# A change to a kernel

A Trainium2 kernel in raw Bass. Each change is traced through the code before it is run; then its result is given, and at the end why.

## The inputs

From the reference program:

~~~python
D_MODEL = 1024
BATCH = 1
SEQ = 1024
DEPTH = 1
DEC_BATCH = 8
DEC_SEQ = 8
PAST_LEN = 256
PAGE_SIZE = 128
CONV_WIDTH = D_MODEL // 2
SB_HEADS = 8
SB_HEAD_DIM = 64
SB_WIDTH = SB_HEADS * SB_HEAD_DIM
KSIZE = 3
D_FF = 2816
PLE_DIM = 256
Q_BLOCK = 128
EPS = 1e-6
SB_BIAS_INIT = -6.0
IN_SIZES = [CONV_WIDTH] * 3 + [SB_WIDTH] * 3 + [D_MODEL] * 2
N_IN = sum(IN_SIZES)
IN_SPLITS = np.cumsum(IN_SIZES)[:-1].tolist()
kernel_name = "gated_shortconv_stickbreaking_convffn_decode_step"
_drawn_inputs = setup_inputs
def setup_inputs(seed: int = 0) -> dict:
    key = jax.random.key(seed)
    ks = iter(jax.random.split(key, 40))
    f32 = jnp.float32
    n_pages = PAST_LEN // PAGE_SIZE
    n_used = DEC_BATCH * n_pages
    n_pool = n_used + n_used // 4
    def nrm(shape, scale=1.0):
        return jax.random.normal(next(ks), shape, f32) * scale
    def gain(shape):
        return 1.0 + 0.05 * jax.random.normal(next(ks), shape, f32)
    x_prompt = nrm((BATCH, SEQ, D_MODEL))
    x_sample = nrm((DEC_BATCH, DEC_SEQ, D_MODEL))
    cache_k = nrm((DEPTH, n_pool, PAGE_SIZE, SB_HEADS, SB_HEAD_DIM))
    cache_v = nrm((DEPTH, n_pool, PAGE_SIZE, SB_HEADS, SB_HEAD_DIM))
    state_conv = nrm((DEPTH, DEC_BATCH, KSIZE - 1, CONV_WIDTH))
    state_ffn_conv = nrm((DEPTH, DEC_BATCH, KSIZE - 1, 2 * D_FF))
    page_table = jax.random.permutation(next(ks), n_pool)[:n_used].reshape(DEC_BATCH, n_pages).astype(jnp.int32)
    p_prompt = nrm((DEPTH, BATCH, SEQ, PLE_DIM))
    p_sample = nrm((DEPTH, DEC_BATCH, DEC_SEQ, PLE_DIM))
    return {
        "x_prompt": x_prompt, "x_sample": x_sample,
        "cache_k": cache_k, "cache_v": cache_v,
        "state_conv": state_conv, "state_ffn_conv": state_ffn_conv,
        "page_table": page_table, "p_prompt": p_prompt, "p_sample": p_sample,
        "g_pre_mix": gain((DEPTH, D_MODEL)),
        "w_in": nrm((DEPTH, D_MODEL, N_IN), D_MODEL ** -0.5),
        "w_conv_a": nrm((DEPTH, KSIZE, CONV_WIDTH), KSIZE ** -0.5),
        "w_a": nrm((DEPTH, CONV_WIDTH, D_MODEL), CONV_WIDTH ** -0.5),
        "w_b": nrm((DEPTH, SB_WIDTH, D_MODEL), SB_WIDTH ** -0.5),
        "sb_bias": SB_BIAS_INIT + nrm((DEPTH, SB_HEADS), 0.1),
        "w_o": nrm((DEPTH, D_MODEL, D_MODEL), D_MODEL ** -0.5),
        "g_post_mix": gain((DEPTH, D_MODEL)),
        "g_pre_ffn": gain((DEPTH, D_MODEL)),
        "w_up": nrm((DEPTH, D_MODEL, 2 * D_FF), D_MODEL ** -0.5),
        "w_conv_f": nrm((DEPTH, KSIZE, 2 * D_FF), KSIZE ** -0.5),
        "b_conv_f": nrm((DEPTH, 2 * D_FF), 0.01),
        "w_down": nrm((DEPTH, D_FF, D_MODEL), D_FF ** -0.5),
        "g_post_ffn": gain((DEPTH, D_MODEL)),
        "w_ple": nrm((DEPTH, PLE_DIM, D_MODEL), PLE_DIM ** -0.5),
        "g_ple_gate": gain((DEPTH, D_MODEL)),
        "w_ple_gate": nrm((DEPTH, D_MODEL, D_MODEL), D_MODEL ** -0.5),
        "g_post_ple": gain((DEPTH, D_MODEL)),
    }
def setup_inputs(seed=0):
    import zlib
    import numpy as np
    out = dict(_drawn_inputs(seed))
    spreads = {}
    factors = {'sb_bias': 8.0, 'b_conv_f': 7.739, 'g_ple_gate': 5.719}
    for name, (base, spread) in spreads.items():
        noise = np.random.default_rng([zlib.crc32(name.encode()), seed]).standard_normal(out[name].shape)
        drawn = base * np.exp(spread * noise) if base else spread * noise
        out[name] = __import__('jax').numpy.asarray(drawn.astype(out[name].dtype))
    for name, factor in factors.items():
        out[name] = (out[name] * factor).astype(out[name].dtype)
    return out
~~~

## The kernel

This version passes the check below. Parts that the changes do not touch are left out, as marked.

~~~python
from contextlib import ExitStack, contextmanager
import concourse.bass as bass
from concourse import mybir
F32 = mybir.dt.float32
F32R = mybir.dt.float32r
I32 = mybir.dt.int32
ALU = mybir.AluOpType
ACT = mybir.ActivationFunctionType
ds = bass.ds
P = 128
D = 1024
KD = D // P
# ... lines 13 to 15 left out
TOK = SEQ + NS
GROUPS = [(0, 384), (384, 384), (768, 320)]
NG = 3
BLK = SEQ // P
CW = 512
NC4 = CW // P
# ... lines 22 to 30 left out
GAINS = ["g_pre_mix", "g_post_mix", "g_pre_ffn", "g_post_ffn", "g_ple_gate", "g_post_ple"]
STEPS = [(h, qh, kb) for h in range(2) for qh in range(2) for kb in range(4 * qh + 3, -1, -1)]
# ... lines 33 to 43 left out
def step_shape(s):
    if s == SAMPLE:
        return 0, 384, True, True, True
    h, qh, kb = STEPS[s]
    q0 = max(kb * P, qh * 512)
# ... lines 49 to 55 stand in the diff
        n += gap + k
        ends.append(n)
# ... lines 58 to 63 stand in the diff
    def __init__(self):
        self.base, self.turn = 0, None
    def at(self, d=0):
        v = self.base + d
        return v if self.turn is None else v + self.turn
    def step(self, k=1):
        self.base += k
        return self.at()
# ... lines 72 to 74 left out
        before = {c: c.base for c in adds}
# ... lines 76 to 82 left out
        c.base = before[c] + n * per
def build(nc, inp, out, gate_spill):
    with ExitStack() as ctx:
# ... lines 86 to 89 left out
        def at(name, shape, offset, dt=F32):
            size = 4
            for x in shape[1:]:
                size *= x
            assert BASE + offset + size <= TOP, (name, offset + size)
            return nc.alloc_sbuf_tensor_at(name, shape, dt, offset=BASE + offset)
# ... lines 96 to 131 left out
        ident = a.take("ident", [P, P])
        ones = a.take("ones", [P, P])
# ... lines 134 to 139 left out
        gains = a.take("gains", [P, 6 * KD])
        bias = a.take("bias", [P, 8])
# ... lines 142 to 146 left out
        ss = a.take("ss", [P, TOK])
# ... lines 148 to 153 left out
        gnat = a.take("gnat", [6 * KD, P])
        brow = a.take("brow", [1, 8])
# ... lines 156 to 188 left out
        a = Region(NORM + 2 * TOK * 4, RTOP)
        pl, ph = a.take("pl", [P, 2, TOK], F32R), a.take("ph", [P, 2, TOK], F32R)
        def f(t):
# ... lines 192 to 197 stand in the diff
        x_in = [sem(f"x_in{g}") for g in range(NG)]
        const_in = sem("const_in")
# ... lines 200 to 213 left out
        g_ss = sem("g_ss")
# ... lines 215 to 220 left out
        a_sq = sem("a_sq")
# ... lines 222 to 231 left out
        d_unit = sem("d_unit")
        d_r = sem("d_r")
        d_ms = sem("d_ms")
# ... lines 235 to 240 left out
        d_xlo = sem("d_xlo")
# ... lines 242 to 247 left out
        p_unit = sem("p_unit")
        p_m = sem("p_m")
        p_sum = sem("p_sum")
# ... lines 251 to 286 left out
        def part(t, g):
            o, w = GROUPS[g]
            return t[..., o:o + w]
# ... lines 290 to 299 left out
        def _(sp):
            def hold(sem_, value):
                sp.wait_ge(sem_, value)
                sp.sem_inc(sp_held, 1)
            job = Count()
            def load(parts):
                if job.base >= 2:
                    hold(d_lo, job.at(-1))
                s = job.base % 2
                for dst, src in parts(raw[s]):
                    sp.dma_start(dst, src).then_inc(raw_in[s], 16)
                job.step()
            def tall(w, col):
                def parts(r):
                    r = r[:, :].rearrange("p (k n) -> p k n", n=P)
                    return [(r[:, 4 * i:4 * i + 4, :], w[:, 4 * i:4 * i + 4, ds(col, P)]) for i in range(2)]
                return parts
# ... lines 317 to 319 left out
                    return [(r[:, i:i + 1, :], w[:, ds(k + i, 1), col:col + 512]) for i in range(2)]
                return parts
# ... lines 322 to 338 stand in the diff
            miscn.base = 2
            def rows_in(c):
                sp.dma_start(cwr[0:2 * NB, :], st_c[:, ds(c * P, P)]).then_inc(cwr_in, 16)
                sp.dma_start(cwr[2 * NB:2 * NB + 3, :], wc[:, ds(c * P, P)]).then_inc(cwr_in, 16)
            def cached(c, q, dst, src, done):
                for i in range(4):
                    e = 4 * q + i
                    pg, b = 1 - e // NB, e % NB
                    page = sp.value_load(pgt[0:1, b * PAGES + pg:b * PAGES + pg + 1], min_val=0, max_val=NPOOL - 1)
                    sp.dma_start(dst(q, i), src[ds(page, 1), :, ds(c * P, P)].rearrange("o p d -> p (o d)")).then_inc(done, 16)
# ... lines 349 to 352 left out
            def gate_out(c, n, back=0):
                half, sub = (n - 6) // 2, (n - 6) % 2
                for g in range(NG):
                    o, w = GROUPS[g]
                    hold(d_unit, unitn.at(3 * n + g + 1 - back))
# ... lines 358 to 364 stand in the diff
                keys(c, 2)
                load(in_job(c, 3))
                hold(p_m, miscn.at(3))
                keys(c, 3)
                for n in range(4, NIN):
                    load(in_job(c, n))
# ... lines 371 to 376 left out
                    if n == 7 and not last:
                        hold(p_m, miscn.at(11))
# ... lines 379 to 381 left out
                if not last:
                    load(in_job(c + 1, 0))
                    gate_out(c, NIN - 2)
                    load(in_job(c + 1, 1))
# ... lines 386 to 388 left out
                unitn.step(3 * NIN)
# ... lines 390 to 412 left out
            def gates(m, s):
                for h in range(2):
                    sp.dma_start(gat[2 * s + h][:, :], gate_spill[ds(h * KD + m, 1), :, :].rearrange("o p t -> p (o t)")).then_inc(gat_in[s], 16)
# ... lines 416 to 427 left out
            sp.dma_start(xn2[:, :, :], xp).then_inc(x2_in, 16)
            sp.dma_start(xn2s[:, :], xsm).then_inc(x2_in, 16)
# ... lines 430 to 432 left out
            def up_rows(t, misc):
                if misc is not None:
                    hold(p_m, misc)
                for h in range(2):
                    col = ds(t * P + h * FF, P)
                    sp.dma_start(fr[0:16, h, :], st_f[:, col]).then_inc(cwr_in, 16)
                    sp.dma_start(fr[16:19, h, :], wf[:, col]).then_inc(cwr_in, 16)
                    sp.dma_start(fr[19:20, h, :], inp["b_conv_f"][:, col]).then_inc(cwr_in, 16)
# ... lines 441 to 460 left out
            sp.dma_start(pn[:, 0:BLK, :], pp).then_inc(p_in, 16)
            sp.dma_start(pn[0:NS, BLK, :], psm).then_inc(p_in, 16)
# ... lines 463 to 476 left out
        def _(pool):
# ... lines 478 to 503 left out
            sqn = Count()
            def fold(gain):
# ... lines 506 to 510 left out
                else:
                    r = raw[s][:, :].rearrange("p (k n) -> p k n", n=P)
                    gv = gains[:, gain * KD:(gain + 1) * KD].unsqueeze(2).to_broadcast([P, KD, P])
                    g.tensor_tensor(r, r, gv, ALU.mult).then_inc(g_fold, 1)
                job.step()
            def add_square(gr):
                k = sqn.base
                if k:
                    pool.wait_ge(g_ss, gsn.at())
                gsn.step()
                pool.wait_ge(a_sq, sqn.step())
                w = GROUPS[gr][1]
                g.tensor_tensor(part(ss[:, :], gr), part(ss[:, :], gr), sq[k % 2][:, 0:w], ALU.add).then_inc(g_ss, 1)
            def clear_sums():
                then(g.memset(ss[:, :], 0.0))
            gsn = Count()
            clear_sums()
# ... lines 528 to 536 stand in the diff
            for n in range(NIN - 2):
                fold(0)
            with loop(pool, 4, {job: 2, rawn[0]: 32, rawn[1]: 32}):
# ... lines 540 to 544 left out
            clear_sums()
            with loop(pool, 3, {job: 2, rawn[0]: 32, rawn[1]: 32, sqn: 6, gsn: 6}):
                for s in range(2):
                    for gr in range(NG):
                        add_square(gr)
                    fold(None)
            for s in range(2):
                for gr in range(NG):
                    add_square(gr)
# ... lines 554 to 563 left out
            pool.wait_ge(a_sq, sqn.at())
# ... lines 565 to 579 left out
            pool.wait_ge(p_unit, ENDS[LAST_UP])
# ... lines 581 to 594 left out
            for i, (gr, k) in enumerate(order):
                low(gr, k)
                sqn.step()
# ... lines 598 to 600 left out
            clear_sums()
            with loop(pool, 3, {job: 2, rawn[0]: 32, rawn[1]: 32, sqn: 6, gsn: 6}):
                for s in range(2):
                    fold(4)
                    for gr in range(NG):
                        add_square(gr)
            for s in range(2):
                for gr in range(NG):
                    add_square(gr)
# ... lines 610 to 612 left out
        @block.scalar
        def _(act):
            s_ = nc.scalar
            me = Count()
            job, unit, sqn, mis, rtn = Count(), Count(), Count(), Count(), Count()
            gsn, smn, msn = Count(), Count(), Count()
            xhn = Count()
            def then(ins):
                ins.then_inc(a_self, 1)
                act.wait_ge(a_self, me.step())
            fld = Count()
            def ends(j):
                if fld.turn is None:
                    return ENDS[j]
                n, per = turn_jobs
                return ENDS[j + n] - per + fld.turn
            def whi():
                s = job.base % 2
                act.wait_ge(g_fold, job.at(1))
                if job.base >= 2:
                    act.wait_ge(p_unit, ends(job.base - 2))
                s_.activation(wh[s][:, :], raw[s][:, :], ACT.Copy).then_inc(a_hi, 1)
                job.step()
            pmn = Count()
            def evac(ops, done=None):
                b = mb_[mis.base % 2]
                mis.step()
                if done is None:
                    act.wait_ge(p_m, pmn.step())
                else:
                    act.wait_ge(p_av, done)
                for i, (dst, src) in enumerate(ops(b)):
                    ins = s_.activation(dst, src, ACT.Copy)
                ins.then_inc(a_m, 1)
            def square(src, gr):
                k = sqn.base
                if gsn.base >= 2:
                    act.wait_ge(g_ss, gsn.at(-1))
                gsn.step()
# ... lines 652 to 658 stand in the diff
                k = sqn.base
                sqn.step()
                s_.activation(sq[k % 2][:, 0:GROUPS[gr][1]], src, ACT.Square).then_inc(a_sq, 1)
            def rsqrt(summed=False):
                for gr in range(NG):
                    if summed:
                        act.wait_ge(d_ms, msn.step())
                    else:
                        act.wait_ge(d_unit, unit.step())
                    then(s_.activation(part(rt[:, :], gr), part(ms[:, :], gr), ACT.Ln))
                    s_.activation(part(rt[:, :], gr), part(rt[:, :], gr), ACT.Exp, scale=-0.5).then_inc(a_rt, 1)
# ... lines 670 to 685 stand in the diff
                evac(lambda b: [(cwt[:, :], b[:, 0:19])])
                whi()
                evac(lambda b: [(pkT[:, 0:512], b[:, :])])
                whi()
                for q in range(1, 4):
                    evac(lambda b: [(pkT[:, q * 512:(q + 1) * 512], b[:, :])])
                whi()
                def natural(kind, g):
# ... lines 694 to 705 left out
                    evac(ops)
                    act.wait_ge(a_m, mis.at())
# ... lines 708 to 719 left out
                for n in range(SLOTS):
# ... lines 721 to 737 left out
                    if n < NSTEP:
# ... lines 739 to 746 left out
                        s_.activation(t, t, ACT.Ln, bias=1.0).then_inc(a_ln, 1)
# ... lines 748 to 751 left out
                    if n >= 3 and step_shape(n - 3)[4]:
# ... lines 753 to 761 left out
                        else:
                            h, qh, _ = STEPS[s]
# ... lines 764 to 773 left out
                act.wait_ge(a_m, mis.at())
                act.dma_start(cp_o[:, ds(c * P, P)], sot[0:2, 0, :]).then_inc(so_out, 16)
                evac(lambda b: [(sot[:, 1, :], b[0:2 * NB, 0:P])])
                act.wait_ge(a_m, mis.at())
# ... lines 778 to 785 left out
            act.wait_ge(p_unit, ENDS[39])
            act.wait_ge(d_unit, ENDS[39])
# ... lines 788 to 798 left out
            def merge_hi(m):
                for gr in range(NG):
                    act.wait_ge(d_x, mrg.step())
                    s_.activation(part(bh[:, ds(m, 1), :].rearrange("p o t -> p (o t)"), gr), ma[gr][:, 0:GROUPS[gr][1]],
# ... lines 803 to 805 left out
            with loop(act, 4, {fld: 12, job: 2, mrg: 6, xhn: 6, gn[0]: 32, gn[1]: 32}) as t:
                for s in range(2):
                    whi()
# ... lines 809 to 812 left out
            def squares(m):
                for gr in range(NG):
# ... lines 815 to 820 stand in the diff
                for s in range(2):
                    whi()
                    squares(t * 2 + s)
                fld.step(6)
            rsqrt()
            dxn = Count()
            dxn.base = 8 * NG
            def update(done, n):
                for gr in range(NG):
                    for k in range(KD):
# ... lines 831 to 833 left out
                        square_summed(part(y[:, k, :], gr), gr, gr * KD + k)
                smn.step(24)
            update(d_unit, unit)
            rsqrt(True)
            cgn, acn = Count(), Count()
            def rows(pr):
                evac(lambda b: [(fw[pr][:, :, :], b[:, 0:40].rearrange("p (h n) -> p h n", h=2))])
# ... lines 841 to 847 left out
            def states(t):
                act.wait_ge(so_out, soo.at())
                evac(lambda b: [(fsot[:, :, :], b[0:18, 0:2 * P].rearrange("r (h n) -> r h n", h=2))])
                act.wait_ge(a_m, mis.at())
# ... lines 852 to 855 left out
            def ffn(t, first):
# ... lines 857 to 862 left out
                if not first:
                    whi()
                    whi()
                    act.wait_ge(p_unit, unit.at(30))
# ... lines 867 to 884 left out
            act.wait_ge(p_sum, smn.at())
            u0 = unit.base
            def squares_of(m):
                for gr in range(NG):
                    act.wait_ge(d_unit, u0 + NG * m + gr + 1)
# ... lines 890 to 895 left out
            for i in range(2 * NG):
                act.wait_ge(p_unit, unit.step())
                gr, k = i // 2, i % 2
                s_.activation(part(ph[:, k, :], gr), ub[(unit.base - 1) % 3][:, 0:GROUPS[gr][1]], ACT.Copy).then_inc(a_xhi, 1)
# ... lines 900 to 913 left out
            def gate(m):
                for gr in range(NG):
                    act.wait_ge(d_unit, unit.step())
# ... lines 917 to 920 left out
            act.wait_ge(p_sum, smn.at())
# ... lines 922 to 933 left out
            for i in range(NG * KD):
# ... lines 935 to 937 left out
                act.wait_ge(p_unit, unit.step())
                b = ub[(unit.base - 1) % 3][:, 0:384].rearrange("p (b n) -> p b n", n=P)
# ... lines 940 to 952 left out
        def _(dve):
# ... lines 954 to 959 left out
            def wlo():
                s = job.base % 2
                dve.wait_ge(a_hi, job.step())
                v.tensor_tensor(wl[s][:, :], raw[s][:, :], f(wh[s][:, :]), ALU.subtract).then_inc(d_lo, 1)
# ... lines 964 to 970 stand in the diff
                else:
                    dve.wait_ge(p_sum, summed + KD * (gr + 1))
                    v.tensor_scalar(part(ms[:, :], gr), banks[3 + gr][:, 0:GROUPS[gr][1]], 1.0 / D, EPS, ALU.mult, ALU.add).then_inc(d_ms, 1)
                    msn.step()
            def newton(gr, summed=None):
                if summed is None:
                    dve.wait_ge(d_unit, unit.at())
                else:
                    dve.wait_ge(d_ms, msn.at())
                dve.wait_ge(a_rt, rtn.step())
                r0, m, r = (part(x[:, :], gr) for x in (rt, ms, rs))
                t = tmp[gr % 2][:, 0:GROUPS[gr][1]]
# ... lines 983 to 985 left out
            def rstat(summed=None):
                for gr in range(NG):
                    mean(gr, summed)
                for gr in range(NG):
                    newton(gr, summed)
                dve.wait_ge(d_r, rtn.at())
            dve.wait_ge(g_const, 2)
# ... lines 993 to 1005 stand in the diff
                v.tensor_tensor(dst, b, part(rs[:, :], gr), ALU.mult).then_inc(d_unit, 1)
            def conv(src, dsts, w, bcol, done):
                views = [(lambda j: src[:, j:j + SEQ], dsts[0]),
                         (lambda j: src[:, US:UW].rearrange("p (b t) -> p b t", t=NT + 2)[:, :, j:j + NT], dsts[1])]
                for j in range(3):
                    for i, (xv, d) in enumerate(views):
                        if j == 0 and bcol is None:
                            ins = v.tensor_scalar(d, xv(0), w[0], None, ALU.mult)
                        elif j == 0:
# ... lines 1015 to 1019 left out
                        elif i == 1:
# ... lines 1021 to 1024 left out
            def pair(c):
                v.tensor_copy(bias2[:, 0:2], bias[:, ds(c * 2, 2)])
                then(v.tensor_scalar(bias2[:, 2:4], bias[:, ds(c * 2, 2)], 1 / SCALE, None, ALU.mult))
# ... lines 1028 to 1034 left out
                dve.wait_ge(d_unit, unit.at())
# ... lines 1036 to 1043 left out
                dve.wait_ge(p_m, pm.at(5))
# ... lines 1045 to 1048 left out
                dve.wait_ge(a_m, mis.at(1))
                v.tensor_copy(us[:, :, 0:2], cwt[:, 0:16].rearrange("p (b t) -> p b t", t=2))
                taps = []
                def fill(i):
# ... lines 1053 to 1058 left out
                    if kind == 0:
                        for j, (d, cols) in enumerate(padded(uc, gr)):
                            ins = v.tensor_tensor(d, like(b[:, cols], d), like(part(rs[:, :], gr)[:, cols], d), ALU.mult)
                        ins.then_inc(d_unit, 1)
                    elif kind == 1:
                        scaled(tm1[:, 0:w], b, gr)
                        dve.wait_ge(d_unit, unit.at())
                        for d, cols in padded(uc, gr):
                            then(v.tensor_tensor(d, like(tm1[:, 0:w][:, cols], d), d, ALU.mult))
                        if gr == 2:
                            cc = cout[:, ds(c, 1), :].rearrange("p o t -> p (o t)")
                            wts = [cwt[:, 16 + j:17 + j] for j in range(3)]
                            dve.wait_ge(p_m, pm.at(0))
# ... lines 1072 to 1074 left out
                    elif kind == 2:
                        scaled(tm1[:, 0:w], b, gr)
                        dve.wait_ge(d_unit, unit.at())
# ... lines 1078 to 1123 left out
            for src, hi, lo in ((cout, ch, cl), (oT, oh, ol)):
                for k in range(NC4):
                    dve.wait_ge(a_xhi, xhn.step())
                    v.tensor_tensor(lo[:, k, :], src[:, k, :], f(hi[:, k, :]), ALU.subtract).then_inc(d_xlo, 1)
            sg, mg = Count(), Count()
            def merge(m, s):
# ... lines 1130 to 1132 left out
                for gr in range(NG):
                    b = bank(gr)
                    v.tensor_tensor(ma[gr][:, 0:GROUPS[gr][1]], b, part(gat[2 * s][:, :], gr), ALU.mult).then_inc(d_unit, 1)
                dve.wait_ge(a_sig, sg.at(2))
                sg.step(2)
                for gr in range(NG):
                    w = GROUPS[gr][1]
                    b = bank(gr)
                    v.tensor_tensor(mb[gr][:, 0:w], b, part(gat[2 * s + 1][:, :], gr), ALU.mult).then_inc(d_unit, 1)
                    dve.wait_ge(d_unit, unit.at())
                    v.tensor_tensor(ma[gr][:, 0:w], ma[gr][:, 0:w], mb[gr][:, 0:w], ALU.add).then_inc(d_x, 1)
                for gr in range(NG):
                    dve.wait_ge(a_xhi, xhn.step())
                    hi = part(bh[:, ds(m, 1), :].rearrange("p o t -> p (o t)"), gr)
                    lo = part(bl[:, ds(m, 1), :].rearrange("p o t -> p (o t)"), gr)
                    v.tensor_tensor(lo, ma[gr][:, 0:GROUPS[gr][1]], f(hi), ALU.subtract).then_inc(d_mrg, 1)
# ... lines 1149 to 1152 left out
            def plain(m):
                for gr in range(NG):
                    b = bank(gr)
                    v.tensor_copy(part(y[:, ds(m, 1), :].rearrange("p o t -> p (o t)"), gr), b).then_inc(d_unit, 1)
# ... lines 1157 to 1161 left out
            def normed(gain, gr, k):
                yy = part(y[:, k, :], gr)
                col = gain * KD + k
                v.scalar_tensor_tensor(out=yy, in0=yy, scalar=gains[:, col:col + 1], in1=part(rs[:, :], gr),
# ... lines 1166 to 1183 left out
                dve.wait_ge(d_t, tn.at(0 if i == len(order) else -1))
            def add_turned(gr, k):
                yy = part(y[:, k, :], gr)
# ... lines 1187 to 1193 stand in the diff
            pmf = Count()
            pmf.base = 2 + NC4 * PM_ITER
            fln, gln, acn = Count(), Count(), Count()
            dve.wait_ge(g_acc0, 1)
            def states_in(pr, back):
                dve.wait_ge(a_m, mf.at(back))
                for h, u in enumerate((ug, uv)):
# ... lines 1201 to 1203 left out
            def into(u):
                for gr in range(NG):
# ... lines 1206 to 1208 left out
                    ins.then_inc(d_unit, 1)
                dve.wait_ge(d_unit, unit.at())
# ... lines 1211 to 1218 left out
            def states_out(back):
                dve.wait_ge(p_m, pmf.at(back))
# ... lines 1221 to 1229 left out
            def act_lo(k):
                dve.wait_ge(a_xhi, xhn.step())
                v.tensor_tensor(fl[:, k, :], cg[:, :], f(fh[:, k, :]), ALU.subtract).then_inc(d_xlo, 1)
            def down_unit(m, gr):
                b = bank(gr)
                yy = part(y[:, m, :], gr)
                v.tensor_tensor(yy, yy, b, ALU.add).then_inc(d_unit, 1)
# ... lines 1237 to 1274 left out
            for half in range(2):
                wlo()
# ... lines 1277 to 1281 left out
            for i in range(6):
# ... lines 1283 to 1285 left out
                v.tensor_tensor(part(pl[:, k, :], gr), b, part(f(ph[:, k, :]), gr), ALU.subtract).then_inc(d_unit, 1)
# ... lines 1287 to 1291 left out
            for m in range(KD):
                if m % 4 == 0:
                    wlo()
                for gr in range(NG):
                    if m >= KD // 2:
                        next(res)
# ... lines 1298 to 1304 stand in the diff
                for gr in range(NG):
                    w = GROUPS[gr][1]
# ... lines 1307 to 1311 left out
            with loop(dve, 3, {job: 2, unit: 6, sgn: 6}) as t:
                for s in range(2):
                    wlo()
                    gate(t * 2 + s)
            wlo()
# ... lines 1317 to 1325 left out
            for _ in residual(5, low_added, add_high):
                pass
        @block.tensor
        def _(pe):
            t_ = nc.tensor
# ... lines 1331 to 1340 stand in the diff
                for i, (h, l, xhi, xlo) in enumerate(terms):
                    t_.matmul(b, h, xhi, start=(i == 0), stop=False)
                    t_.matmul(b, h, xlo, start=False, stop=False)
                    ins = t_.matmul(b, l, xhi, start=False, stop=(i == n - 1))
                ins.then_inc(p_unit, 1)
# ... lines 1346 to 1348 left out
            def tall(s, k):
                return wh[s][:, k * P:(k + 1) * P], wl[s][:, k * P:(k + 1) * P]
            def tile(gr, s, hi, lo, ks=range(KD), k0=0):
                products(gr, [(*tall(s, k), part(hi[:, k - k0, :], gr), part(lo[:, k - k0, :], gr)) for k in ks])
# ... lines 1353 to 1361 stand in the diff
                pe.wait_ge(a_sq, sqn.step())
                t_.matmul(banks[3 + gr][:, 0:GROUPS[gr][1]], ones[:, :], sq[j % 2][:, 0:GROUPS[gr][1]],
                          start=(k == 0), stop=(k == KD - 1), skip_group_check=True).then_inc(p_sum, 1)
            def misc():
                pe.wait_ge(a_m, mis.at(-1))
                b = mb_[mis.base % 2]
# ... lines 1368 to 1377 stand in the diff
                b = free_bank()
                for j, bl_ in enumerate(group_blocks(gr)):
                    if bl_ < BLK:
                        ins = turned(b[:, j * P:(j + 1) * P], nat[:, bl_, k * P:(k + 1) * P])
# ... lines 1382 to 1393 stand in the diff
                u0 = unit.base
                b = misc()
                pe.wait_ge(cwr_in, cwn.step(32))
                pe.sem_inc(pe_held, 1)
                turned(b[:, 0:19], cwr[:, :], 19).then_inc(p_m, 1)
                def past(q):
# ... lines 1400 to 1403 left out
                    ins.then_inc(p_m, 1)
                def new_rows(src, u, gr):
                    pe.wait_ge(d_unit, unit.at(u + gr + 1 - (unit.base - u0)))
                    b = misc()
                    for j, bl_ in enumerate(group_blocks(gr)):
                        w = block_rows(bl_)
                        ins = turned(b[0:w, j * P:(j + 1) * P], src[:, bl_ * P:bl_ * P + w])
                    ins.then_inc(p_m, 1)
# ... lines 1412 to 1425 left out
                def scores(s):
                    o, w, dg, first, last = step_shape(s)
# ... lines 1428 to 1448 left out
                def within(s):
                    o, w, dg, first, last = step_shape(s)
# ... lines 1451 to 1453 left out
                    if s < SAMPLE:
                        both(pb_[:, o:o + w], tri, s, 0, w, first).then_inc(p_tri, 1)
# ... lines 1456 to 1462 left out
                def rest(s):
                    o, w, dg, first, last = step_shape(s)
                    pe.wait_ge(d_sub, att.at(s + 1))
                    both(pb_[:, o:o + w], comp, s, 0, w, False).then_inc(p_comp, 1)
                def values(s):
                    o, w, dg, first, last = step_shape(s)
# ... lines 1469 to 1483 left out
                def piece(i, k):
# ... lines 1485 to 1493 left out
                    if k == KD - 1:
                        ins.then_inc(p_unit, 1)
# ... lines 1496 to 1512 left out
                turned(misc()[0:2, 0:P], so[:, 0:2]).then_inc(p_m, 1)
                turned(misc()[0:2 * NB, 0:P], so[:, 2:18]).then_inc(p_m, 1)
            with loop(pe, NC4, {job: NIN, unit: 3 * NIN, mis: M_ITER, att: NSTEP, cmp: len(COMPS), cwn: 32,
                                pkn[0]: 128, pkn[1]: 128, pvn: 256, son: 1, qn: 1}):
                pair()
# ... lines 1518 to 1527 stand in the diff
                for s in range(2):
                    branches(s)
            pe.wait_ge(d_mrg, 8 * NG)
            with loop(pe, 4, {job: 2, unit: 6}):
                for s in range(2):
                    begin_job()
# ... lines 1534 to 1540 stand in the diff
            for i in range(NG * KD + 2):
                if i < NG * KD:
                    x_turned(i // KD, i % KD, xn2, xn2s)
                if i >= 2:
                    summed(i - 2)
            xlo = Count()
            xlo.base = 2 * NC4
# ... lines 1548 to 1553 left out
            def rows_turned():
# ... lines 1555 to 1559 left out
                ins.then_inc(p_m, 1)
            def states_turned():
# ... lines 1562 to 1565 left out
                ins.then_inc(p_m, 1)
# ... lines 1567 to 1576 left out
            def ffn(first):
                up(not first, first)
                if not first:
                    pe.wait_ge(d_xlo, xlo.at())
# ... lines 1581 to 1588 left out
            pe.wait_ge(d_xlo, xlo.at())
# ... lines 1590 to 1595 left out
            pe.wait_ge(d_unit, unit.at())
            ssn.step(24)
            sqn.base += KD * NG
            for half in range(2):
                begin_job()
                if half:
                    stat()
                for m in range(4):
                    for gr in range(NG):
                        products(gr, [(wh[half][:, k * 512 + m * P:k * 512 + (m + 1) * P], wl[half][:, k * 512 + m * P:k * 512 + (m + 1) * P],
                                       part(ph[:, k, :], gr), part(pl[:, k, :], gr)) for k in range(2)])
                        if half and NG * m + gr >= 2:
                            summed(NG * m + gr - 2)
            for i in range(NG * KD // 2 - 2, NG * KD):
                summed(i)
            pe.wait_ge(g_lo, 2 * KD * NG)
            with loop(pe, 4, {job: 2, unit: 6}):
                for s in range(2):
                    begin_job()
# ... lines 1615 to 1621 stand in the diff
                for k in range(KD):
                    i = gr * KD + k
                    if i >= 3:
                        pe.wait_ge(a_nat, i - 2)
                        b = ub[unit.base % 3]
                        unit.step()
                    else:
                        b = free_bank()
                    pe.wait_ge(d_x, dx + i + 1)
                    for j, bl_ in enumerate(group_blocks(gr)):
                        w = block_rows(bl_)
                        ins = turned(b[0:w, j * P:(j + 1) * P], y[:, k, bl_ * P:bl_ * P + w])
                    ins.then_inc(p_unit, 1)
# ... lines 1635 to 1637 left out
_INS = ["x_prompt", "x_sample", "cache_k", "cache_v", "state_conv", "state_ffn_conv", "page_table", "p_prompt",
        "p_sample", "g_pre_mix", "w_in", "w_conv_a", "w_a", "w_b", "sb_bias", "w_o", "g_post_mix", "g_pre_ffn",
# ... lines 1640 to 1645 left out
def kernel(**inputs):
# ... lines 1647 to 1650 left out
    arrays, inp, out = {}, {}, {}
    for name in _INS:
        arrays[f"in_{name}"] = np.ascontiguousarray(inputs[name])
        inp[name] = nc.dram_tensor(f"in_{name}", arrays[f"in_{name}"].shape, mybir.dt.from_np(arrays[f"in_{name}"].dtype),
# ... lines 1655 to 1661 left out
~~~

## The check

Each version is built for the chip and then run in the instruction-level simulator with its race detector on. The run must end, and the outputs must be finite and agree with the reference within bounds. A version can fail by a data race, a semaphore race, a deadlock, NaN or inf, wrong values, a read of memory that it has not written, or a refusal by the build. The simulator fills memory that was never written with NaN and refuses most reads of bytes that still belong to an earlier tile.

## Change 1, to the kernel above

~~~diff
--- before.py
+++ after.py
@@ -49,7 +49,7 @@
     return q0 - qh * 512, qh * 512 + 512 - q0, kb >= 4 * qh, kb == 4 * qh + 3, kb == 0
 COMPS = [s for s in range(NSTEP) if not step_shape(s)[4]]
 def job_ends():
-    n, ends = 27, []
+    n, ends = KD * NG, []
     for units in ([3] * 40 + [6] * 8 + [3] * 8 + [(27, 3)] + [3] * 3 + [3, 3, 12, 12, 3, 3] * 10 + [12] * 2
                   + [(6, 12), (3, 12)] + [3] * 8):
         gap, k = units if isinstance(units, tuple) else (0, units)
@@ -58,6 +58,7 @@
     return ends
 ENDS = job_ends()
 LAST_UP = NC4 * 10 + 8 + 8 + 4 + 60 - 1
+WIDE0, WIDE1 = ENDS[NC4 * 10 + 16] - 3, ENDS[LAST_UP + 2]
 XHI1 = 2 * NC4 + KD * NG
 XHI2 = XHI1 + KD * NG + NFF + 2 * NG
 class Count:
@@ -192,6 +193,8 @@
             return t.bitcast(F32)
         banks = [nc.alloc_psum_tensor(f"bank{i}", [P, 512], F32) for i in range(8)]
         ub = banks[0:3]
+        def unit_bank(u):
+            return banks[(u - WIDE0) % 6] if WIDE0 <= u < WIDE1 else ub[u % 3]
         sb_ = banks[3:5]
         pb_ = banks[5]
         mb_ = banks[6:8]
@@ -322,17 +325,17 @@
             def in_job(c, n):
                 start, stride = IN_COLS[n]
                 return tall(w_in, c * stride + start)
-            for i, n in enumerate(GAINS):
-                sp.dma_start(gnat[i * KD:(i + 1) * KD, :], inp[n].rearrange("l (k p) -> (l k) p", p=P)).then_inc(const_in, 16)
-            sp.dma_start(brow[:, :], inp["sb_bias"]).then_inc(const_in, 16)
             for g in range(NG):
                 bs = [b for b in group_blocks(g) if b < BLK]
                 sp.dma_start(xn[:, bs[0]:bs[-1] + 1, :], xp[:, bs[0]:bs[-1] + 1, :]).then_inc(x_in[g], 16)
                 if g == NG - 1:
                     sp.dma_start(xn[0:NS, BLK, :], xsm).then_inc(x_in[g], 16)
                 if g == 0:
+                    for i, n in enumerate(GAINS):
+                        sp.dma_start(gnat[i * KD:(i + 1) * KD, :], inp[n].rearrange("l (k p) -> (l k) p", p=P)).then_inc(const_in, 16)
+                    sp.dma_start(brow[:, :], inp["sb_bias"]).then_inc(const_in, 16)
                     load(in_job(0, 0))
-                    load(in_job(0, 1))
+            load(in_job(0, 1))
             sp.dma_start(pgt[:, :], inp["page_table"].rearrange("b g -> (b g)").rearrange("(o n) -> o n", o=1)).then_inc(page_in, 16)
             hold(page_in, 16)
             miscn, avn = Count(), Count()
@@ -358,7 +361,7 @@
                     sp.dma_start(gate_spill[ds(half * KD + sub + 2 * c, 1), :, o:o + w].rearrange("o p t -> p (o t)"),
                                  stg[g][:, 0:w]).then_inc(stg_out[g], 16)
             unitn = Count()
-            unitn.base = 27
+            unitn.base = KD * NG
             def pair(c, last):
                 load(in_job(c, 2))
                 hold(p_m, miscn.at(2))
@@ -528,9 +531,7 @@
             pool.wait_ge(a_m, 1)
             fold(0)
             fold(0)
-            for gr in range(NG):
-                for k in range(KD):
-                    add_square(gr)
+            sqn.step(KD * NG)
             with loop(pool, NC4 - 1, {job: NIN, rawn[0]: 16 * NIN, rawn[1]: 16 * NIN}):
                 for n in range(NIN):
                     fold(0)
@@ -652,7 +653,7 @@
                 sqn.step()
                 s_.activation(sq[k % 2][:, 0:GROUPS[gr][1]], src, ACT.Square).then_inc(a_sq, 1)
             def square_summed(src, gr, i):
-                if i == 0:
+                if i == 0 and gsn.base:
                     act.wait_ge(g_ss, gsn.at())
                 if i >= 2:
                     act.wait_ge(p_sum, smn.at(i - 1))
@@ -670,16 +671,19 @@
             def tables(name):
                 s_.preload_act_table_set(name)
             tables("natural_log_exp_and_others")
-            evac(lambda b: [(gains[:, :], b[:, 0:6 * KD])])
-            evac(lambda b: [(bias[:, :], b[:, 0:8])])
-            whi()
             for gr in range(NG):
                 for k in range(KD):
                     act.wait_ge(p_unit, unit.step())
                     b = ub[(unit.base - 1) % 3][:, 0:GROUPS[gr][1]]
                     s_.activation(part(xh[:, k, :], gr), b, ACT.Copy)
-                    square(b, gr)
-            rsqrt()
+                    square_summed(b, gr, gr * KD + k)
+                if gr == 0:
+                    evac(lambda b: [(gains[:, :], b[:, 0:6 * KD])])
+                    evac(lambda b: [(bias[:, :], b[:, 0:8])])
+                if gr == 1:
+                    whi()
+            smn.step(KD * NG)
+            rsqrt(True)
             stn = [Count() for _ in range(NG)]
             vno, soo, att = Count(), Count(), Count()
             def pair(c, it):
@@ -815,6 +819,7 @@
                     act.wait_ge(d_unit, unit.step())
                     square(part(y[:, ds(m, 1), :].rearrange("p o t -> p (o t)"), gr), gr)
             tables("natural_log_exp_and_others")
+            act.wait_ge(p_sum, smn.at())
             act.wait_ge(d_mrg, 8 * NG)
             turn_jobs = (2, 6)
             with loop(act, 4, {fld: 6, job: 2, unit: 6, sqn: 6, gsn: 6}) as t:
@@ -964,7 +969,7 @@
             def bank(gr):
                 u = unit.base
                 dve.wait_ge(p_unit, unit.step())
-                return ub[u % 3][:, 0:GROUPS[gr][1]]
+                return unit_bank(u)[:, 0:GROUPS[gr][1]]
             def mean(gr, summed=None):
                 if summed is None:
                     v.tensor_scalar(part(ms[:, :], gr), bank(gr), 1.0 / D, EPS, ALU.mult, ALU.add).then_inc(d_unit, 1)
@@ -993,13 +998,13 @@
             v.tensor_copy(tri[:, :], trif[:, :])
             v.tensor_copy(comp[:, :], compf[:, :])
             v.tensor_copy(full[:, :], ones[:, :]).then_inc(d_const, 1)
-            wlo()
             for gr in range(NG):
                 for k in range(KD):
                     b = bank(gr)
                     dve.wait_ge(a_sq, unit.at())
                     v.tensor_tensor(part(xl[:, k, :], gr), b, part(f(xh[:, k, :]), gr), ALU.subtract).then_inc(d_unit, 1)
-            rstat()
+            wlo()
+            rstat(0)
             pm, mis, att, stn, son = Count(), Count(), Count(), [Count() for _ in range(NG)], Count()
             cmp = Count()
             def scaled(dst, b, gr):
@@ -1187,7 +1192,7 @@
                 v.tensor_tensor(yy, yy, bank(gr), ALU.add).then_inc(d_unit, 1)
             for _ in residual(1, last_normed, add_turned):
                 pass
-            rstat(0)
+            rstat(KD * NG)
             xhn.base += KD * NG
             mf = Count()
             mf.base = 2 + NC4 * M_ITER
@@ -1298,7 +1303,7 @@
                     v.tensor_copy(part(ple[:, m, :], gr), bank(gr)).then_inc(d_unit, 1)
             for _ in res:
                 pass
-            rstat(24)
+            rstat(2 * KD * NG)
             en, sgn = Count(), Count()
             sgn.base = 16
             def gate(m):
@@ -1331,10 +1336,18 @@
             job, unit, mis, att, cmp = Count(), Count(), Count(), Count(), Count()
             def free_bank():
                 u = unit.base
-                if u >= 3:
+                if WIDE0 <= u < WIDE0 + 6:
+                    pe.wait_ge(d_unit, WIDE0)
+                    if u == WIDE0 + 3:
+                        pe.wait_ge(d_ms, 2 * NG)
+                elif WIDE0 <= u < WIDE1:
+                    pe.wait_ge(d_unit, unit.at(-5))
+                elif WIDE1 <= u < WIDE1 + 3:
+                    pe.wait_ge(d_unit, WIDE1)
+                elif u >= 3:
                     pe.wait_ge(d_unit, unit.at(-2))
                 unit.step()
-                return ub[u % 3]
+                return unit_bank(u)
             def products(gr, terms, last_of_job=False):
                 b = free_bank()[:, 0:GROUPS[gr][1]]
                 n = len(terms)
@@ -1353,9 +1366,9 @@
             def stat():
                 for gr in range(NG):
                     b = free_bank()[:, 0:GROUPS[gr][1]]
-                    pe.wait_ge(g_ss, ssn.base - (8 * (NG - 1 - gr) if ssg[0] else 0))
+                    pe.wait_ge(g_ss, ssn.base)
                     t_.matmul(b, ones[:, :], part(ss[:, :], gr), start=True, stop=True).then_inc(p_unit, 1)
-            ssn, ssg, sqn = Count(), [True], Count()
+            ssn, sqn = Count(), Count()
             def summed(i):
                 gr, k = i // KD, i % KD
                 j = sqn.base
@@ -1368,10 +1381,6 @@
                 mis.step()
                 return b
             pe.wait_ge(g_const, 2)
-            pe.wait_ge(const_in, 16 * 7)
-            t_.transpose(mb_[0][:, 0:6 * KD], gnat[:, :], ident[0:6 * KD, 0:6 * KD]).then_inc(p_m, 1)
-            t_.matmul(mb_[1][:, 0:8], ones[0:1, :], brow[:, :], start=True, stop=True).then_inc(p_m, 1)
-            mis.base = 2
             def turned(b, src, rows=P):
                 return t_.transpose(b, src, ident[0:rows, 0:rows])
             def x_turned(gr, k, nat, smp):
@@ -1382,12 +1391,19 @@
                     else:
                         ins = turned(b[:, j * P:j * P + NS], smp[:, k * P:(k + 1) * P], NS)
                 ins.then_inc(p_unit, 1)
-            for gr in range(NG):
-                pe.wait_ge(x_in[gr], 32 if gr == 2 else 16)
-                for k in range(KD):
+            for i in range(NG * KD + 2):
+                gr, k = i // KD, i % KD
+                if i < NG * KD:
+                    if k == 0:
+                        pe.wait_ge(x_in[gr], 32 if gr == 2 else 16)
                     x_turned(gr, k, xn, xn[0:NS, BLK, :])
-            ssn.step(24)
-            stat()
+                if i >= 2:
+                    summed(i - 2)
+                if i == KD:
+                    pe.wait_ge(const_in, 16 * 7)
+                    t_.transpose(mb_[0][:, 0:6 * KD], gnat[:, :], ident[0:6 * KD, 0:6 * KD]).then_inc(p_m, 1)
+                    t_.matmul(mb_[1][:, 0:8], ones[0:1, :], brow[:, :], start=True, stop=True).then_inc(p_m, 1)
+                    mis.base = 2
             pe.wait_ge(d_const, 1)
             cwn, pkn, pvn, son, qn = Count(), [Count(), Count()], Count(), Count(), Count()
             def pair():
@@ -1518,10 +1534,21 @@
             def branches(s, first=False):
                 begin_job()
                 for i, (hi, lo) in enumerate(((ch, cl), (oh, ol))):
-                    if first:
-                        pe.wait_ge(d_xlo, NC4 * (i + 1))
-                    for gr in range(NG):
-                        tile(gr, s, hi, lo, range(NC4 * i, NC4 * (i + 1)), NC4 * i)
+                    if not first:
+                        for gr in range(NG):
+                            tile(gr, s, hi, lo, range(NC4 * i, NC4 * (i + 1)), NC4 * i)
+                        continue
+                    bs = [free_bank()[:, 0:GROUPS[gr][1]] for gr in range(NG)]
+                    for k in range(NC4):
+                        h, l = tall(s, NC4 * i + k)
+                        pe.wait_ge(d_xlo, NC4 * i + k + 1)
+                        for gr, b in enumerate(bs):
+                            xhi, xlo = part(hi[:, k, :], gr), part(lo[:, k, :], gr)
+                            t_.matmul(b, h, xhi, start=(k == 0), stop=False, skip_group_check=True)
+                            t_.matmul(b, h, xlo, start=False, stop=False, skip_group_check=True)
+                            ins = t_.matmul(b, l, xhi, start=False, stop=(k == NC4 - 1), skip_group_check=True)
+                            if k == NC4 - 1:
+                                ins.then_inc(p_unit, 1)
             branches(0, True)
             branches(1)
             with loop(pe, 3, {job: 2, unit: 12}):
@@ -1534,7 +1561,6 @@
                     for gr in range(NG):
                         tile(gr, s, bh, bl)
             ssn.step(24)
-            ssg[0] = False
             stat()
             sqn.base = 2 * KD * NG
             pe.wait_ge(x2_in, 32)
@@ -1615,7 +1641,6 @@
                     for gr in range(NG):
                         tile(gr, s, bh, bl)
             ssn.step(24)
-            ssg[0] = False
             stat()
             dx = 2 * KD * NG
             for gr in range(NG):
~~~

### Trace

1. Diff hunks in order.
- `job_ends` starts at 24 instead of 27. `WIDE0`, `WIDE1` and `unit_bank` are new and put units on banks 0-5 inside a range.
- SP: the `gnat`/`brow` loads move behind the first x load, and `load(in_job(0, 1))` moves after all x loads. `unitn.base` is 24.
- Pool: the 24 first `add_square` calls become `sqn.step(24)`.
- ACT: `square_summed` skips its `g_ss` wait when `gsn.base` is 0. The first phase uses `square_summed`, moves two evacs and `whi`, then runs `rsqrt(True)`. A `p_sum` wait is added before the w_o loop.
- DVE: `bank` uses `unit_bank`, `wlo` moves, and `rstat` gets 0, 24, 48.
- PE: new `free_bank` waits. `stat` drops its `ssg` term. The gains transpose moves to i == 8, and `summed` is interleaved. `branches(0, True)` runs k-outer over three banks.

2. Unit totals. 24 + 120 = 144 (ENDS[39]), +48 = 192 (ENDS[47]), +24 = 216 (ENDS[55]), +27 +3 = 246 (ENDS[56]). So WIDE0 = 243. Then +9 = 255, +360 = 615 (ENDS[119]), +24 = 639 = WIDE1. Both ends are multiples of 3, and a 36-unit ffn period is a multiple of 6, so bank choice is stable over loop turns.

3. Do wide units reuse a bank too early? Units 243-248 wait `d_unit` >= 243. Unit 246 takes bank 3, which held the second set of sums, and waits `d_ms` >= 6. Two `rstat` calls give exactly 3 + 3. Unit 249 waits `unit.at(-5)` = 244, which is unit 243 finished. Units 639-641 wait 639, and 642 waits 640. ACT's direct `ub` reads of the six `ph` units start at 639, where `unit_bank` gives `ub[u % 3]` again. The readers in omitted ffn lines cannot be seen.

4. First phase, can it lock? At i = 2 PE transposes x, then `summed(0)` waits `a_sq` >= 1. ACT square 2 waits `p_sum` >= 1, from `summed(0)`. At i = 8 PE needs `d_unit` >= 6 and `a_sq` >= 7. ACT had squares 0-7 with `p_sum` >= 6 at most, reached at i = 7. PE then emits the gains transpose, and ACT's evac waits `p_m` 1 and 2. `whi` after group 1 waits `g_fold` >= 1; Pool's fold needs only `a_m` >= 1 plus a load. At i = 24 and 25 PE only sums 22 and 23. No cycle.

5. Does the mean read complete sums, and who writes banks 3-5 next? `mean` waits `p_sum` >= 8, 16, 24, and `rsqrt(True)` waits `d_ms` 1, 2, 3. Attention's `sb_`/`pb_` follow projections that DVE scales with `rs`, computed after those means in DVE order. `sq` slots are covered by `p_sum` >= i-1.

6. Is the moved constant load safe? PE reads `gnat` after `const_in` >= 112, and ACT fills `gains` before Pool's `a_m` >= 1 passes. The address overlap of `gnat` with other buffers is in omitted lines.

7. k-outer branches: three banks are open, one accumulation group each, so no `first_mm` clears a neighbour's bits. `d_xlo` >= 4i+k+1 matches DVE's order of four `cl` then four `ol`. The next set waits for merges that DVE runs after all eight, with no cycle.

8. Count of `g_ss`. Pool now increments it first in the w_o phase. `ssn.step(24)` gives 24, and `stat` waits 24. Pool's `a_sq` starts at 25, matching `sqn` = 24. PE's `sqn.base` = 48 agrees with 24 + 24.

9. ACT's `gsn` is different: only `square` steps it, and it no longer runs in the first phase. So at the w_o loop `gsn.base` is 0, where it was 24. `square` has `if gsn.base >= 2: act.wait_ge(g_ss, gsn.at(-1))`. This is a Python test made once, while `loop(act, 4, {... gsn: 6})` emits the body for all turns (`base` plus `turn`).
- Body positions 0 and 1 (s = 0, gr = 0, 1) therefore have no `g_ss` wait on any turn.
- Turn 0 is closed by the added `act.wait_ge(p_sum, smn.at())`: slots 0 and 1 were last read by `summed(22)` and `summed(23)`.
- Turn 1: w_o squares 6 and 7 write `sq[0]` and `sq[1]`. Pool's adds 4 and 5 read those slots, so `g_ss` >= 5 and >= 6 are needed. The last wait of turn 0, at position 5, is `g_ss` >= 4.

10. Does another wait cover it? `squares` waits only `d_unit`, from DVE copies that do not themselves wait for Pool. `whi` waits `g_fold`. With ACT one job ahead, the `whi` before squares(2) is for job 51, whose `fold(None)` follows Pool's adds 3, 4, 5.
- Add 5 itself waits `g_ss` >= 5 before issue, so add 4 is finished and square 6 closes.
- Add 5 is merely issued before `fold(None)`. The body of that branch is omitted. If it is an engine instruction, it finishes behind add 5. If it is a bare sequencer increment, which suits a fold with no arithmetic, the Trainium skill's PSUM page says such an increment can fire while earlier engine work is in flight.
- In that case ACT square 7 overwrites `sq[1]` unordered with Pool's read in add 5. The same holds at squares 13 and 19.

11. Later uses: at the first `update`, `gsn.base` is 24 and `act.wait_ge(g_ss, 24)` is present. `smn` at 24 fits PE's second set of sums.

12. Weighing. Bank widening, counts and startup order close on printed lines. The one lost protection is the `g_ss` wait at the head of later w_o turns, left to `g_fold` alone. A `fold(None)` that only increments gives a data race on `sq[1]` between ACT and Pool. The forecast is that race, with doubt because the branch is omitted.

Verdict before the run: it fails with a data race (chance of passing: 36 in 100).

### Result

The version failed with a data race.

~~~text
RaceCondition: Single-core race (core 0)
WRITE(sq1_90) without proper synchronization with prior op READ(sq1_90) which is Pool instruction #65, but this WRITE is only synchronized with Pool instructions through #64.
Prior Instruction I-2105 :  PL TensorTensor wait:S[a_sq]>=R[Pool_tmp_2102] out=[dt.float32@ss_88_set+768:[[1088, 128], [1, 320]]] in=[dt.float32@ss_88_set+768:[[1088, 128], [1, 320]], dt.float32@sq1_90_set:[[384, 128], [1, 320]]] op=AluOpType.add  update:S[g_ss]++1
Current Instruction I-3421 : ACT Activation out=[dt.float32@sq1_90_set:[[384, 128], [1, 384]]] in=[dt.float32@y_55_set:R[Activation_tmp_3419][[8704, 128], [1, 384]], 0, 1, 0] func=ActivationFunctionType.Square  update:S[a_sq]++1
~~~

## Trying a fix

Steps 9 and 10 found it: Pool instruction #65, the `ss_88_set+768` add that reads `sq1_90`, is add 5, and the ACT `Square` is square 7, synchronized only through #64. The repair belongs in `square`: its guard must not drop the `g_ss` wait on later turns.

~~~diff
--- before.py
+++ after.py
@@ -648,6 +648,5 @@
             def square(src, gr):
                 k = sqn.base
-                if gsn.base >= 2:
-                    act.wait_ge(g_ss, gsn.at(-1))
+                act.wait_ge(g_ss, gsn.at(-min(gsn.base, 1)))
                 gsn.step()
                 sqn.step()
~~~

Position 0 of turn t now waits `g_ss` >= 6t and position 1 the same, so adds 4 and 5 finish before squares 6 and 7. Turn 0 asks for 0, as Pool's own first `add_square` does. No cycle appears, since those adds need only squares already issued. Later positions keep their values. The remaining doubt is a second fault behind the first, likely in the wide banks, whose left-out ffn readers are unseen. Chance of passing: 77 in 100.

The patched version passed the check.

The run confirms that a `g_ss` wait at the head of later turns closes the race; the patched version was not run on a chip. The patch cures the fault and keeps all of change 1. Position 0 of turn t waits for 6t where slot reuse needs 6t-1, which gives up the overlap of square 6 with add 5. A wait at the head of each turn in `squares` would also do. The pass does not test the wide banks alone.

## Why change 1 failed

`square` tests `if gsn.base >= 2:` in Python, once per emitted body, so a wait dropped there is missing on all turns. Before change 1, the first 24 squares stepped `gsn`, and a base of 24 put the wait in each body position.

The rule comes from the code and the run. The Trainium skill's PSUM page says that a sequencer increment can fire with engine work in flight, so if `fold(None)` is such an increment, as its left-out branch leaves open, a chip could overwrite `sq[1]` mid-read (not run).

The trace in hindsight. The verdict was right. Step 9 decided it, with the build-time test and `gsn.base` 0, and step 10 named the pair and explained why add 4 is covered. Step 10's reading of `fold(None)` as a bare increment rested on a left-out branch; the result makes it likely. Steps 3 and 6 left omitted reads and address overlaps open, and the failed run does not settle them; the repair leaves those parts alone and the patched version passes the check.

To carry over. When a change stops stepping a counter early in a kernel, check every later build-time test on that counter, above all inside an emitted loop, where a wait dropped for the first trip is dropped on all trips.
